# A change to a kernel

A Trainium2 kernel in raw Bass. Each change is traced through the code before it is run; then its result is given, and at the end why.

## The inputs

From the reference program:

~~~python
D_MODEL = 1024
BATCH = 1
SEQ = 256
DEPTH = 1
M_HEADS = 4
M_V_WIDTH = 2 * D_MODEL
M_QK_WIDTH = D_MODEL
M_DV = M_V_WIDTH // M_HEADS
M_DK = M_QK_WIDTH // M_HEADS
M_CHUNK = 128
CONV_K = 4
A_HEADS = D_MODEL // 128
A_DH = 64
A_QK_WIDTH = A_HEADS * 2 * A_DH
A_V_WIDTH = A_HEADS * 2 * A_DH
Q_BLOCK = 128
REL_BUCKETS = 32
REL_MAX_DIST = 128
EPS = 1e-6
SPLITS = (M_QK_WIDTH, M_QK_WIDTH, M_V_WIDTH, M_V_WIDTH, M_V_WIDTH, M_HEADS, M_HEADS,
          A_QK_WIDTH, A_QK_WIDTH, A_V_WIDTH, A_V_WIDTH, D_MODEL, D_MODEL)
N_IN = 3 * M_QK_WIDTH - M_QK_WIDTH + 3 * M_V_WIDTH + 2 * M_HEADS + 2 * A_QK_WIDTH + 2 * A_V_WIDTH + 2 * D_MODEL
GRID_W = 64
CTX_LEN = 256
CONV_WIDTH = D_MODEL // 2
RET_HEADS = 4
RET_HEAD_DIM = (D_MODEL - CONV_WIDTH) // RET_HEADS
RET_WIDTH = RET_HEADS * RET_HEAD_DIM
MIX_WIDTH = CONV_WIDTH + RET_WIDTH
RET_CHUNK = 128
ROPE_BASE = 10000.0
N_EXPERTS = 16
EC_CAPACITY_FACTOR = 2
D_EXPERT = 2 * D_MODEL
RMS_EPS = 1e-6
GN_EPS = 1e-6
def setup_inputs(seed=0):
    out = dict(first_inputs(seed))
    for name, value in second_inputs(seed + 1).items():
        if name != "x":
            out[name + "_2"] = value
    return out
def setup_inputs(seed=0):
    import zlib
    import numpy as np
    out = dict(_drawn_inputs(seed))
    spreads = {}
    factors = {'conv_b': 8.0,
     'lam_q1': 8.0,
     'lam_q2': 8.0,
     'anorm_g': 3.077,
     'post_ffn_g_2': 4.016,
     'conv_b_2': 3.101,
     'ret_norm_g_2': 2.87,
     'b_router_2': 8.0}
    for name, (base, spread) in spreads.items():
        noise = np.random.default_rng([zlib.crc32(name.encode()), seed]).standard_normal(out[name].shape)
        drawn = base * np.exp(spread * noise) if base else spread * noise
        out[name] = __import__('jax').numpy.asarray(drawn.astype(out[name].dtype))
    for name, factor in factors.items():
        out[name] = (out[name] * factor).astype(out[name].dtype)
    return out
~~~

## The kernel

This version passes the check below. Parts that the changes do not touch are left out, as marked.

~~~python
from contextlib import ExitStack
import math
import numpy as np
import concourse.bass as bass
from concourse import mybir
F32 = mybir.dt.float32
F32R = mybir.dt.float32r
ALU = mybir.AluOpType
ACT = mybir.ActivationFunctionType
AX = mybir.AxisListType.X
P = 128
T = 256
NT = T // P
D = 1024
KD = D // P
W = 512
MH, MDV, MDK = 4, 512, 256
AH, ADH = 8, 64
RH, RD = 4, 128
NBUCKET, MAXDIST = 32, 128
NE, CAP, DE = 16, 32, 2048
# ... lines 22 to 29 left out
ROWS, COLS, CONST, EARLY, LATE = {}, {}, {}, {}, {}
def _lay(table, *items):
    at = 0
# ... lines 33 to 36 left out
_lay(ROWS, ("final_g", D), ("ret_norm_g", W), ("b_router", NE), ("decay", 2 * RH), ("lam", 4 * ADH))
# ... lines 38 to 40 left out
_lay(CONST, ("ident", P), ("iota", P), ("causal", P))
# ... lines 42 to 44 left out
def constants():
    one = np.zeros((P, CONST["all"][1]), np.float32)
    def put(a, table, name, v):
        s, n = table[name]
        a[:v.shape[0], s:s + n] = v.reshape(v.shape[0], n)
    p, j = np.arange(P)[:, None], np.arange(P)[None, :]
    put(one, CONST, "ident", (p == j).astype(np.float32))
# ... lines 52 to 83 left out
SLOTS = (
# ... lines 85 to 143 left out
    after = {}
# ... lines 145 to 180 left out
        if h == 3:
            break
    for q in range(4):
        misc[4 + q % 2].append(f"AF{q}")
    for q in range(4):
        misc[4 + q % 2].append(f"CF{q}")
    for q in range(4):
        misc[4 + q % 2].append(f"YF{q}")
    for q in range(4):
        misc[4 + q].append(f"XF{q}")
    misc[6].append("BR2")
    for q in range(2):
        misc[4 + q].append(f"QF{q}")
    for q in range(2):
        misc[4 + q].append(f"KF{q}")
    for q in range(2):
        misc[6 + q].append(f"ST{q}")
    for h in range(RH):
        misc[4 + h % 2].append(f"RS{h}")
    for q in range(2):
        misc[6 + q].append(f"RV{q}")
    for q in range(2):
        misc[4 + q].append(f"RF{q}")
    for t in range(NT):
        misc[6] += [f"H2F{t}0"]
        misc[7] += [f"H2F{t}1"]
        misc[4 + t] += [f"LG{t}"]
    for b in misc:
        uses[b] += misc[b]
    return uses
BANK_USES = _bank_uses()
USE = {name: (b, i) for b, names in BANK_USES.items() for i, name in enumerate(names)}
NCH = 12
E_FIRST = 12
E_PAIRS = 5
LAST_AT = (6, 2)
E_ORDER = (16, 0, 66, 82, "HT", 34, "ring2", "ring0", "WS0", "WS2", 50, 16)
E_PAIR_AT = (66, "ring0", "WS0", 34, 0)
E_PAIR_FREE = (4, 8, 10, 11, 12)
class Order:
    def __init__(self, e, own):
        self.e, self.own, self.n, self.counts, self.behind = e, own, 0, {}, None
    def mark(self, to):
        if to is None:
            self.n += 1
            return self.own, self.n
        if isinstance(to, tuple):
            return to
        self.counts[to.name] = self.counts.get(to.name, 0) + 1
        return to, self.counts[to.name]
def build(nc, dram, out):
    ctx = ExitStack()
    with ctx:
        sems = {}
        def S(name):
            if name not in sems:
                sems[name] = ctx.enter_context(nc.semaphore(name))
            return sems[name]
        FULL = [S(f"full{b}") for b in range(8)]
        FREE = [S(f"free{b}") for b in range(8)]
        def full(name):
            return FULL[USE[name][0]], USE[name][1] + 1
        def free(name):
            return FREE[USE[name][0]], USE[name][1] + 1
        MEM_AT = 16512
        RING_AT, WS_AT, HT_AT, X_AT, ARENA_AT, KEEP_AT = 0, 32, 64, 80, 88, 200
        named = [0]
        def buf(kb, *shape, dtype=F32):
            named[0] += 1
            n = int(np.prod(shape))
            v = nc.alloc_sbuf_tensor_at(f"b{named[0]}", [P, n], dtype, offset=MEM_AT + int(kb * 1024))[:, :]
            if len(shape) == 2:
                return v.rearrange("p (a b) -> p a b", a=shape[0])
            if len(shape) == 3:
                return v.rearrange("p (a b c) -> p a b c", a=shape[0], b=shape[1])
            return v
        def at(kb, *shape, dtype=F32):
            return buf(ARENA_AT + kb, *shape, dtype=dtype)
        kept = [0]
        def small(*shape, dtype=F32):
            n = int(np.prod(shape))
            v = buf(KEEP_AT + kept[0] / KB, *shape, dtype=dtype)
# ... lines 263 to 265 left out
        ps = ctx.enter_context(nc.psum_tensor("ps", [P, 8, W], F32))
# ... lines 267 to 273 left out
        wr, wr2 = small(KD, NE), small(KD, NE)
        SC2C, SH2C, SC8, SH8, brt1, brt2 = small(KD), small(KD), small(8), small(8), small(NE), small(NE)
        brt, table, lg, lgs, lt1, lt2 = small(NE), small(AH), small(2 * RH), small(2 * RH), small(2 * RH), small(2 * RH)
# ... lines 277 to 285 left out
        msq, hsq, mrs, osq = small(NT, 2), small(NT), small(NT), small(NT, 2)
        aff, rmax = small(NT, NE), small(NT)
        ONE = small(NT, CAP)
        over, same, rank = small(NT), small(NT), small(NT)
# ... lines 290 to 295 left out
        ident, iota, causal = (part(const, CONST, n) for n in ("ident", "iota", "causal"))
# ... lines 297 to 304 left out
        QT, KT = at(0, KD, T), at(8, KD, T)
# ... lines 306 to 342 left out
        ACC, FG2, GG2, FJ = buf(HT_AT, NT, D), buf(HT_AT, NT, D), buf(HT_AT + 8, D), [buf(HT_AT + 12 + 2 * i, W) for i in range(2)]
        HD, HTT, YS = at(98, W), at(100, 4, P), at(102, W)
        AFFR, Z, XS, XT, GT = at(106, NT, P), at(107, NT, P), at(108, T), at(109, 2, P), at(110, T)
        junk = [at(106 + i, T) for i in range(4)]
        E_AT = {"HT": HT_AT, "ring0": RING_AT, "ring2": RING_AT + 16, "WS0": WS_AT, "WS2": WS_AT + 16}
        EW = [buf(E_AT[w] if w in E_AT else ARENA_AT + w, 4096) for w in E_ORDER]
        EP = [buf(E_AT[w] if w in E_AT else ARENA_AT + w, 8192) for w in E_PAIR_AT]
        OPERAND = {"H": (HTH, HTL), "HM": (HMH, HML), "HA": (HAH, HAL), "Y": (YTH, YTL), "C": (CTH, CTL),
                   "H2": (HTH, HTL), "MIX": (MXH, MXL)}
        def operand_ready(kind, kp):
            if kind == "MIX":
                return free(f"RF{kp - 2}") if kp >= 2 else (S("v_mixc"), kp + 1)
            if kind in ("H", "C", "H2"):
                return S("v_mod"), {"H": 1, "C": 5, "H2": 9}[kind] + kp
            return free({"HM": "HF", "HA": "AF", "Y": "YF"}[kind] + str(kp))
        def half_done(g):
            s, kp, first, last, step = HALVES[g]
            return full(SLOTS[s][0] + "b") if last else (S("p_half"), HALF_COUNT[g])
        def ring_free(i):
            what, n = LOADS[i]
            if what == "w":
                return S("v_lo"), 2 * n + 2
            if n >= NADA_PE:
                return S("v_ada"), n - NADA_PE + 1
            return full("R1") if n == NADA_PE - 1 else (S("p_ada"), n + 1)
        def landed(what):
            i = LOAD_AT[what]
            return S(f"ring{i % RING}"), 16 * (i // RING + 1)
        def ada_chunk(a):
            if a < 8:
                return "w_ada_2", 0, 4, 1, a
            if a < 16:
                return "w_ada_2", 2 * D, 4, 1, a - 8
            if a < 20:
                return "w_ada", 2 * D, 2, 2, a - 16
            return "w_ada_2", 4 * D, 4, 1, a - 20
        def expert_weight(n):
            if n < E_FIRST:
                return EW[n], (S(f"ew{n}"), 16)
            m, g = (n - E_FIRST) // 2, n % 2
            return EP[m % E_PAIRS][:, g * 4096:(g + 1) * 4096], (S(f"ew{m % E_PAIRS}"), 16 * (m // E_PAIRS + 2))
        def pair_src(n):
            e_, c = n // NCH, n % NCH // 2
            if c < 4:
                w_ = dram["w_gate"] if c < 2 else dram["w_up"]
                return w_[e_, 512 * (c % 2):512 * (c % 2) + 512, :].rearrange("(p b) n -> p (b n)", b=4)
            return dram["w_down"][e_, 1024 * (c - 4):1024 * (c - 4) + 1024, :].rearrange("(p b) n -> p (b n)", b=8)
        def chunk_src(n):
            return pair_src(n)[:, n % 2 * 4096:(n % 2 + 1) * 4096]
        block = ctx.enter_context(nc.Block())
        @block.sync
        def _(e):
            e.dma_start(X, dram["x"].rearrange("(t p) d -> p t d", p=P)).then_inc(S("x_in"), 16)
            def ada0(i, k):
                for s in range(2):
                    c0 = s * D + i * W
                    src = dram["w_ada"][k * P:(k + 2) * P, c0:c0 + W].rearrange("(k p) n -> p k n", p=P)
                    e.dma_start(ADA0[:, i, k:k + 2, s * W:(s + 1) * W], src).then_inc(S(f"ada0_{i}_{k}"), 16)
            def ring_load(i):
                what, n = LOADS[i]
                if i >= RING:
                    e.wait_ge(*ring_free(i - RING))
                if what == "w":
                    s, kp = HALVES[2 * n][0:2]
                    _, _, w, c0, _ = SLOTS[s]
                    src = dram[w][kp * 2 * P:(kp * 2 + 4) * P, c0:c0 + W].rearrange("(k p) n -> p k n", p=P)
                    if i == 0:
                        e.dma_start(ring[0][:, 0:2], src[:, 0:2]).then_inc(S("w_first"), 16)
                        e.dma_start(ring[0][:, 2:4], src[:, 2:4]).then_inc(S("ring0"), 16)
                        return
                    e.dma_start(ring[i % RING], src).then_inc(S(f"ring{i % RING}"), 16)
                else:
                    w, c0, groups, kt, q = ada_chunk(n)
                    src = dram[w][q * kt * P:(q + 1) * kt * P, c0:c0 + groups * W].rearrange("(k p) n -> p k n", p=P)
# ... lines 417 to 452 left out
            pairs = (NE * NCH - E_FIRST) // 2
# ... lines 454 to 460 left out
            for q in range(4):
                bs = slice(2 * (q % 2), 2 * (q % 2) + 2)
                e.dma_start(last_to[:, bs, q // 2, :], last_from[:, bs, q // 2, :]).then_inc(S(f"ew{E_PAIRS + q}"), 16)
            e.wait_ge(S("v_out"), 1)
            e.dma_start(out[0:P, :], FG2[:, 0, :]).then_inc(S("out"), 16)
            for n in range(2):
                e.wait_ge(S("v_out"), n + 2)
                ns = slice(n * W, (n + 1) * W)
                e.dma_start(out[P:T, ns], FG2[:, 1, ns]).then_inc(S("out"), 16)
            e.wait_ge(S("out"), 3 * 16)
        @block.tensor
        def _(e):
# ... lines 473 to 480 left out
            def mm(o, lhsT, rhs, start, stop):
                return e.matmul(o, lhsT, rhs, start=start, stop=stop, skip_group_check=True)
            def flip(o, i):
                k = i.shape[0]
                return e.transpose(o, i, ident[0:k, 0:k])
# ... lines 486 to 491 left out
            def half(g, ts):
                s, kp, first, last, step = HALVES[g]
                name, kind, w, c0, of = SLOTS[s]
# ... lines 495 to 519 left out
                if kind == "N":
                    for t in ts:
                        bank, tok = pair_of(s)[t], slice(t * P, (t + 1) * P)
# ... lines 523 to 529 left out
                else:
                    for kk in range(2):
                        k = 2 * kp + kk
                        for j in range(4):
                            bank, js = pair_of(s)[j // 2], slice(j * P, (j + 1) * P)
# ... lines 535 to 542 left out
            def ada(a):
                w, c0, groups, kt, q = ada_chunk(a)
# ... lines 545 to 606 left out
            def attn_scores(h):
# ... lines 608 to 612 left out
                for m in range(2):
                    r = slice(ADH * m, ADH * (m + 1))
                    mm(ps[:, 4 + m, 0:T], QAT[r, h, P:T], KAT[r, h, :], True, True)
                for m in range(2):
                    r = slice(ADH * m, ADH * (m + 1))
# ... lines 618 to 634 left out
            def states(d):
# ... lines 636 to 638 left out
                for h in range(RH):
                    hs = slice(h * RD, (h + 1) * RD)
# ... lines 641 to 651 left out
            def ret_values(h):
# ... lines 653 to 660 left out
                hs = slice(h * RD, (h + 1) * RD)
# ... lines 662 to 669 left out
            def keep_clock(n, b=1):
                for _ in range(n):
                    mm(ps[:, b, P:T], ident, ident, True, True)
# ... lines 673 to 699 left out
            for g, ts in UNITS:
# ... lines 701 to 765 left out
                if (s, c) == (36, 0):
                    begin("BR2")
                    e.wait_ge(S("v_wr2"), 1)
                    for k in range(KD):
                        ins = mm(ps[0:1, 6, 0:NE], SH2C[:, k:k + 1], wr[:, k, :], k == 0, k == KD - 1)
# ... lines 771 to 800 left out
                if (s, c) == (43, 2):
                    e.wait_ge(S("v_ry"), 1)
                    flip_pair("RF0", RY, 0)
                    flip_pair("RF1", RY, 2)
                for a in ADA_AT.get((s, c), ()):
                    if a < NADA_PE:
                        ada(a)
                if (s, c) in ADA_SUM:
                    ada_sum(ADA_SUM[s, c])
            def h2_flips(t):
                for g in range(2):
                    b = begin(f"H2F{t}{g}")
                    e.wait_ge(S("v_x2"), 2 * t + g + 1)
                    for k in range(4):
                        ins = flip(ps[:, b, k * P:(k + 1) * P], X[:, t, (4 * g + k) * P:(4 * g + k + 1) * P])
                    ins.then_inc(FULL[b], 1)
            def router(t, g):
                b = USE[f"LG{t}"][0]
                e.wait_ge(*free(f"H2F{t}{g}"))
                for k in range(4 * g, 4 * g + 4):
                    ins = mm(ps[:, b, 0:NE], H2T[t][:, k, :], wr2[:, k, :], k == 0, k == KD - 1)
                if g == 1:
                    ins.then_inc(FULL[b], 1)
            e.wait_ge(S("v_wr2"), 1)
            h2_flips(0)
            begin("LG0")
            keep_clock(2, 4)
            router(0, 0)
            router(0, 1)
            h2_flips(1)
            begin("LG1")
            keep_clock(2, 5)
            router(1, 0)
            router(1, 1)
            keep_clock(8, 7)
            def carry(t, nd):
                mm(ps[:, LAST_AT[t] + nd, :], ident, ACC[:, t, nd * W:(nd + 1) * W], True, False)
            for b in range(8):
                e.wait_ge(FREE[b], len(BANK_USES[b]))
# ... lines 840 to 849 stand in the diff
                    e.wait_ge(S("v_gt"), x)
                for t in range(NT):
                    ins = flip(ps[:, 1, T + t * P:T + (t + 1) * P], AFFR[:, t, :])
                ins.then_inc(S("p_row"), 1)
                if x == 0:
                    keep_clock(10, 7)
                e.wait_ge(S("v_one"), x + 1)
                if x:
                    e.wait_ge(S("v_xt"), 2 * x)
                for t in range(NT):
                    for j in range(4):
                        ins = mm(ps[32 * j:32 * j + 32, 0, 0:T].rearrange("p (q l) -> p q l", l=2), ONE[:, t, :],
                                 XC[:, t, j // 2, j % 2], t == 0, t == NT - 1)
                ins.then_inc(S("p_gath"), 1)
                e.wait_ge(S("v_sel2"), x + 1)
                for t in range(NT):
                    ins = flip(ps[:, 1, t * P:(t + 1) * P], Z[:, t, :])
                ins.then_inc(S("p_zt"), 1)
                e.wait_ge(S("a_xs"), x + 1)
                for b in range(2):
                    ins = flip(ps[:, 0, T + b * P:T + (b + 1) * P], XS[:, b::2])
                ins.then_inc(S("p_xt"), 1)
                e.wait_ge(S("v_xt"), 2 * x + 2)
                for c in range(8):
                    j = c % 4
                    if x and c == 0:
                        e.wait_ge(S("a_sg"), x)
                    if x and c == 4:
                        e.wait_ge(S("v_hd"), x)
                    n = x * NCH + c
                    w, landed_ = expert_weight(n)
                    e.wait_ge(*landed_)
                    for b in range(2):
                        for n_ in range(4):
                            ins = mm(ps[32 * n_:32 * n_ + 32, 2 + c // 4, :].rearrange("p (q l) -> p q l", l=4),
                                     XT[:, b, 32 * j:32 * j + 32], hidden(w, b, n_), j == 0 and b == 0, j == 3 and b == 1)
                    ins.then_inc(S("p_use"), 1)
                    if x == NE - 1 and c in (1, 2):
                        e.wait_ge(S("v_acc1"), NE - 1)
                        carry(0, c - 1)
                e.wait_ge(S("v_hd"), x + 1)
                if x:
                    e.wait_ge(S("a_ht"), x)
                for b in range(4):
                    ins = flip(ps[:, 4, b * P:(b + 1) * P], HD[:, b::4])
                ins.then_inc(S("p_ht"), 1)
                e.wait_ge(S("a_ht"), x + 1)
                if x:
                    e.wait_ge(S("a_y"), x)
                for c in range(8, NCH):
                    j = c - 8
                    n = x * NCH + c
                    w, landed_ = expert_weight(n)
                    if n < NE * NCH - 1:
                        e.wait_ge(*landed_)
                    if n == NE * NCH - 1:
# ... lines 906 to 912 stand in the diff
                e.wait_ge(S("v_gt"), x + 1)
                if x == NE - 1:
                    break
                e.wait_ge(S("a_y"), x + 1)
                for t in range(NT):
                    if t == 1:
                        e.wait_ge(S("v_acc0"), x + 1)
                    if t == 0 and x:
                        e.wait_ge(S("v_acc1"), x)
                    for nd in range(2):
                        r = slice(64 * nd, 64 * nd + 64)
                        ins = mm(ps[:, 6 + nd, :], GT[r, t * P:(t + 1) * P], YS[r, :], True, True)
                    ins.then_inc(S(f"p_sc{t}"), 1)
# ... lines 926 to 938 stand in the diff
            last_part(2)
            last_part(3)
            last_sum(1)
        @block.scalar
        def _(e):
            order = Order(e, S("a_own"))
            def act(o, i, f, scale=1.0, bias=0.0, accum=None, to=None):
                if order.behind:
                    e.wait_ge(*order.behind)
                mark = order.mark(to)
                if accum is None:
                    e.activation(o, i, f, bias=bias, scale=scale).then_inc(mark[0], 1)
                else:
                    e.activation(o, i, f, bias=bias, scale=scale, accum_out=accum).then_inc(mark[0], 1)
                order.behind = mark
            def copy(o, i, to=None, scale=1.0):
                act(o, i, ACT.Copy, scale=scale, to=to)
            def hi(g):
                if g >= NHALF:
                    return
                e.wait_ge(*((S("w_first"), 16) if g == 0 else landed(("w", g // 2))))
                if g >= NWS:
                    e.wait_ge(*half_done(g - NWS))
                slot = ring[LOAD_AT["w", g // 2] % RING]
                copy(WHI[g % NWS], slot[:, 2 * (g % 2):2 * (g % 2) + 2, :], to=S("a_hi"))
            def modulate_hi(name, dst, gs, sh):
                q, b = int(name[2]), USE[name][0]
                if q % 2 == 0:
                    e.wait_ge(*full(name))
                    for i in range(2):
                        k = 2 * q + i
                        act(HS[0][:, i * T:(i + 1) * T], ps[:, b, i * T:(i + 1) * T], ACT.Identity, scale=gs[:, k:k + 1],
                            bias=sh[:, k:k + 1], to=free(name) if i else None)
                else:
                    e.wait_ge(*free(name))
                copy(dst[:, 2 * q:2 * q + 2, :].rearrange("p a b -> p (a b)"), HS[q % 2], to=S("a_mod"))
            def turned_hi(name, dst, k):
                b = USE[name][0]
                e.wait_ge(*full(name))
                copy(dst[:, k:k + 2, :].rearrange("p a b -> p (a b)"), ps[:, b, :], to=S("a_turn"))
            def scaled_hi(name, dst, k, g):
                b = USE[name][0]
                e.wait_ge(*full(name))
                for i in range(2):
                    copy(dst[:, k + i, :], ps[:, b, i * T:(i + 1) * T], scale=g[:, k + i:k + i + 1], to=S("a_turn"))
# ... lines 984 to 988 left out
            def columns(name, o, scale=1.0):
                for i in range(2):
                    n = name + "ab"[i]
                    e.wait_ge(*full(n))
                    copy(o[:, 2 * i:2 * i + 2, :].rearrange("p a b -> p (a b)"), ps[:, USE[n][0], :], to=free(n), scale=scale)
            def conv(name, dst, c0, i):
                n = name + "ab"[i]
                e.wait_ge(*full(n))
                for j in range(2):
                    c = c0 + 2 * i + j
                    act(dst[:, c % KD, :], ps[:, USE[n][0], j * T:(j + 1) * T], ACT.Identity, scale=cw[:, 3, c:c + 1],
                        bias=cb[:, c:c + 1], to=S("a_conv"))
            def conv_silu(name, dst, c0):
                for i in range(2):
                    e.wait_ge(*free(name + "ab"[i]))
                two = dst[:, c0 % KD:c0 % KD + 4, :].rearrange("p a b -> p (a b)")
# ... lines 1005 to 1017 left out
            act(cst, cols[:, 0:3 * KD], ACT.Exp, scale=-1.0, to=S("a_cst"))
            e.wait_ge(S("x_in"), 16)
            for t in range(NT):
                act(XJ[:, t, :], X[:, t, :], ACT.Square, accum=csq[:, t:t + 1], to=S("a_xsq"))
            for q in range(4):
                e.wait_ge(*full(f"XT{q}"))
                copy(XTS[:, q, :], ps[:, 2 + q, :], to=free(f"XT{q}"))
            def tokens_hi(q):
                for i in range(2):
                    k = 2 * q + i
                    act(HTH[:, k, :], XTS[:, q, i * T:(i + 1) * T], ACT.Identity, scale=GS[:, k:k + 1], bias=SH[:, k:k + 1],
# ... lines 1029 to 1035 left out
            for g in range(NHALF):
# ... lines 1037 to 1042 left out
                if (s, c) == (2, 1):
                    e.wait_ge(S("v_ls1"), 1)
                    act(lt1, lt1, ACT.Exp, scale=-1.0, to=S("a_ls1"))
# ... lines 1046 to 1048 left out
                    copy(WIF[0], wif, to=S("a_wif"))
                if s in (2, 4, 6, 8):
                    name, dst, c0 = {2: ("Q0", QT, 0), 4: ("K0", KT, 8), 6: ("Q1", QT, 4), 8: ("K1", KT, 12)}[s]
                    if s > 2 and c < 2:
                        conv(name, dst, c0, c)
                    if s == 2 and c > 1:
                        conv(name, dst, c0, c - 2)
# ... lines 1056 to 1060 left out
                if (s, c) == (3, 2):
                    e.wait_ge(S("v_gabs"), 1)
                    act(gt1, gt1, ACT.Exp, scale=-1.0, to=S("a_gabs"))
                if (s, c) == (6, 0):
                    e.wait_ge(S("v_gm"), 1)
                    act(gf, gf, ACT.Exp, scale=-1.0, to=S("a_gf"))
# ... lines 1067 to 1071 left out
                if s in (9, 11) and c == 0:
                    columns(f"QA{(s - 9) // 2}", QAT[:, 2 * (s - 9):2 * (s - 9) + 4, :], scale=ADH ** -0.5)
# ... lines 1074 to 1080 left out
                if 14 <= s < 22 and c == 1:
                    h = s - 14
                    e.wait_ge(*full(f"AV{h}"))
                    copy(HA[:, :, h * P:(h + 1) * P], ps[:, 6, 0:T].rearrange("p (t e) -> p t e", t=NT))
                    act(AJ[:, 0:P], ps[:, 6, 0:P], ACT.Square, accum=assq[:, h:h + 1])
                    act(AJ[:, P:T], ps[:, 6, P:T], ACT.Square, accum=assq[:, AH + h:AH + h + 1], to=free(f"AV{h}"))
                if 13 <= s < 21 and c == 3:
                    h = s - 13
                    e.wait_ge(*full(f"FL{h}"))
                    copy(AT[h % 2], ps[:, USE[f"FL{h}"][0], 0:3 * P], to=free(f"FL{h}"))
                if 12 <= s < 20 and c == 3:
# ... lines 1092 to 1094 left out
                    for m in range(2):
                        act(L[:, m, 0:T], L[:, m, 0:T], ACT.Exp, bias=mx[:, m, 0:1], accum=sm[:, m, 0:1])
                        act(L[:, m, T:T + P], L[:, m, T:T + P], ACT.Exp, bias=mx[:, m, 1:2], accum=sm[:, m, 1:2],
# ... lines 1098 to 1100 left out
                if 19 <= s < 23 and c == 1:
                    n = s - 19
                    for t in range(NT):
                        u = 2 * n + t
                        e.wait_ge(S("v_og"), u + 1)
                        act(TA[u % 3], HM[:, t, n * W:(n + 1) * W], ACT.Square, accum=hssq[:, u:u + 1], to=S("a_hssq"))
# ... lines 1107 to 1121 left out
                if (s, c) == (24, 3):
                    e.wait_ge(S("cx_in"), 16)
                    for t in range(NT):
                        act(CJ, CXN[:, t, :], ACT.Square, accum=csq[:, t:t + 1], to=S("a_xsq"))
# ... lines 1126 to 1134 left out
                if (s, c) == (34, 0):
                    for t in range(NT):
                        e.wait_ge(S("v_x"), t + 1)
                        act(XJ2[:, t, :], X[:, t, :], ACT.Square, accum=xsq[:, 0, t:t + 1], to=S("a_x"))
                if (s, c) == (34, 1):
                    for t in range(NT):
                        e.wait_ge(S("v_x"), NT + t + 1)
                        act(XJ2[:, t, :], X[:, t, :], ACT.Square, accum=xsq[:, 1, t:t + 1], to=S("a_x"))
# ... lines 1143 to 1163 left out
                if (s, c) in ((37, 2), (37, 3), (38, 2), (38, 3)):
                    h = ((37, 2), (37, 3), (38, 2), (38, 3)).index((s, c))
                    act(XI[:, 0, h, :], part(late, LATE, "n1"), ACT.Exp, scale=lgs[:, h:h + 1])
                    act(XI[:, 1, h, :], part(late, LATE, "n2"), ACT.Exp, scale=lgs[:, RH + h:RH + h + 1], to=S("a_xi"))
# ... lines 1168 to 1171 left out
                if (s, c) == (38, 3):
                    for q in range(2):
                        e.wait_ge(*full(f"QF{q}"))
                        copy(QXT[:, 2 * q:2 * q + 2, :].rearrange("p a b -> p (a b)"), ps[:, 4 + q, :], to=free(f"QF{q}"))
                if (s, c) == (39, 0):
                    rows("V2b", lambda t: VX[:, t, :])
                if (s, c) == (39, 2):
                    for q in range(2):
                        e.wait_ge(*full(f"KF{q}"))
                        copy(KXT[:, 2 * q:2 * q + 2, :].rearrange("p a b -> p (a b)"), ps[:, 4 + q, :], to=free(f"KF{q}"),
                             scale=RD ** -0.5)
                if (s, c) in ((39, 3), (40, 0)):
# ... lines 1184 to 1186 left out
                    copy(SF[:, d, :], ps[:, 6 + d, :], to=free(f"ST{d}"))
                if (s, c) == (40, 0):
                    columns("CC", CVC)
                if (s, c) == (41, 1):
                    e.wait_ge(*free("CXb"))
                    for i in range(4):
                        act(CVM[:, i, :], CVU[:, i, :], ACT.Identity, scale=w2[:, 1, i:i + 1], bias=b2[:, i:i + 1], to=S("a_cv"))
                if (s, c) == (41, 2):
                    for t in range(NT):
                        e.wait_ge(*full(f"RV{t}"))
                        copy(RY[:, t, :], ps[:, 6 + t, :], to=free(f"RV{t}"))
# ... lines 1198 to 1202 left out
                if (s, c) == (42, 1):
                    for q in range(2):
                        e.wait_ge(*free("CB" + "ab"[q]))
                        copy(MXH[:, 2 * q:2 * q + 2, :], CVM[:, 2 * q:2 * q + 2, :], to=S("a_mixc"))
            def first_square(t, n):
                name = f"WP{n}" + "ab"[t]
                e.wait_ge(*full(name))
                act(MJ, ps[:, USE[name][0], :], ACT.Square, accum=msq[:, t, n:n + 1], to=S("a_msq"))
            def second_square(t):
                e.wait_ge(S("v_x2"), 2 * t + 2)
                e.wait_ge(*free("WP1b"))
                act(SJ, X[:, t, :], ACT.Square, accum=hsq[:, t:t + 1], to=S("a_hsq"))
            def h2_turned(t):
                for g in range(2):
                    n = f"H2F{t}{g}"
                    e.wait_ge(*full(n))
                    copy(H2T[t][:, 4 * g:4 * g + 4, :], ps[:, USE[n][0], :].rearrange("p (k n) -> p k n", k=4), to=free(n))
            def softmax_exp(t):
                e.wait_ge(S("v_lmax"), t + 1)
                act(aff[:, t, :], aff[:, t, :], ACT.Exp, accum=rmax[:, t:t + 1], to=S("a_aff"))
            act(warm[:, 0:1], warm[:, 0:1], ACT.Exp)
            first_square(0, 0)
            first_square(0, 1)
            first_square(1, 0)
            first_square(1, 1)
            h2_turned(0)
            second_square(0)
            h2_turned(1)
            softmax_exp(0)
            softmax_exp(1)
            act(warm[:, 0:1], warm[:, 0:1], ACT.Silu)
            for x in range(NE):
                e.wait_ge(S("p_gath"), x + 1)
                copy(XS, ps[:, 0, 0:T], to=S("a_xs"))
                e.wait_ge(S("p_use"), x * NCH + 4)
                if x:
                    e.wait_ge(S("v_hd"), x)
                act(HD, ps[:, 2, :], ACT.Silu, to=S("a_sg"))
                e.wait_ge(S("p_ht"), x + 1)
                copy(HTT.rearrange("p a b -> p (a b)"), ps[:, 4, :], to=S("a_ht"))
                if x:
                    e.wait_ge(S("p_sc1"), x)
                if x < NE - 1:
                    e.wait_ge(S("p_use"), (x + 1) * NCH)
# ... lines 1247 to 1256 stand in the diff
        @block.vector
        def _(e):
            order = Order(e, S("v_own"))
            def tt(o, a, b, op, to=None):
                if order.behind:
                    e.wait_ge(*order.behind)
                mark = order.mark(to)
                e.tensor_tensor(o, a, b, op).then_inc(mark[0], 1)
                order.behind = mark
            def ts(o, a, s1, s2, op0, op1=None, to=None):
                if order.behind:
                    e.wait_ge(*order.behind)
                mark = order.mark(to)
                if op1 is None:
                    e.tensor_scalar(o, a, s1, None, op0).then_inc(mark[0], 1)
                else:
                    e.tensor_scalar(o, a, s1, s2, op0, op1).then_inc(mark[0], 1)
                order.behind = mark
            def stt(o, a, s, b, op0, op1, to=None):
                if order.behind:
                    e.wait_ge(*order.behind)
                mark = order.mark(to)
                e.scalar_tensor_tensor(out=o, in0=a, scalar=s, in1=b, op0=op0, op1=op1).then_inc(mark[0], 1)
                order.behind = mark
            def recip(o, a, to=None):
                if order.behind:
                    e.wait_ge(*order.behind)
                mark = order.mark(to)
                e.reciprocal(o, a).then_inc(mark[0], 1)
                order.behind = mark
            def copy(o, a, to=None):
                if order.behind:
                    e.wait_ge(*order.behind)
                mark = order.mark(to)
                e.tensor_copy(o, a).then_inc(mark[0], 1)
                order.behind = mark
# ... lines 1293 to 1372 left out
            copy(crep, cst[:, 0:KD].unsqueeze(2).broadcast_to([P, KD, 32]))
            copy(crep2[:, :, 0:16], cst[:, KD:2 * KD].unsqueeze(2).broadcast_to([P, KD, 16]))
            copy(crep2[:, :, 16:32], cst[:, 2 * KD:3 * KD].unsqueeze(2).broadcast_to([P, KD, 16]), to=S("v_crep"))
# ... lines 1376 to 1380 left out
            def modulation(i):
                e.wait_ge(*full(f"R0{i}"))
                copy(MOD0[i], ps[:, 7, 0:T], to=free(f"R0{i}"))
# ... lines 1384 to 1403 left out
            def conv(name, dst, c0, i):
                for j in ((0, 1), (2,), (3,))[i]:
                    n = name + "ab"[j // 2]
                    c = c0 + j
# ... lines 1408 to 1424 left out
            def ada(a):
                w, c0, groups, kt, q = ada_chunk(a)
# ... lines 1427 to 1484 left out
            for g in range(NHALF):
# ... lines 1486 to 1517 left out
                if (s, c) == (3, 1):
# ... lines 1519 to 1521 left out
                    copy(gf, ps[32:32 + MH, 6, 0:T], to=free("GATE"))
# ... lines 1523 to 1540 left out
                if (s, c) == (7, 1):
                    e.wait_ge(*full("GF"))
                    copy(ccol, ps[:, 6, 0:8].rearrange("p (t h) -> p t h", t=NT))
                    copy(emcol, ps[:, 6, 8:16].rearrange("p (t h) -> p t h", t=NT), to=free("GF"))
                if (s, c) in ((7, 2), (7, 3)):
# ... lines 1546 to 1548 left out
                    for j in range(2):
# ... lines 1550 to 1552 left out
                        copy(ET[:, h, P:2 * P], nm[:, P:2 * P])
# ... lines 1554 to 1560 left out
                if (s, c) == (9, 0):
                    e.wait_ge(*full("R1"))
                    copy(MODT[0], ps[:, 7, :], to=free("R1"))
# ... lines 1564 to 1661 left out
                if (s, c) == (33, 1):
                    v3, v4 = (ps[:, 6 + i, :].rearrange("p (b n j) -> p n b j", b=4, n=4) for i in range(2))
                    e.wait_ge(*full("R3F"))
                    copy(SH2C.rearrange("p (n b) -> p n b", n=2), v3[:, 2:4, :, 0], to=free("R3F"))
                    e.wait_ge(*full("R4F"))
                    copy(SC2C.rearrange("p (n b) -> p n b", n=2), v4[:, 0:2, :, 0], to=free("R4F"))
                    e.wait_ge(S("router_in"), 32)
                    tt(wr2, wr, SC2C.unsqueeze(2).broadcast_to([P, KD, NE]), ALU.mult, to=S("v_wr2"))
                if (s, c) == (36, 2):
                    e.wait_ge(*full("BR2"))
                    tt(brt1[0:1, :], ps[0:1, 6, 0:NE], brt[0:1, :], ALU.add, to=free("BR2"))
# ... lines 1673 to 1798 left out
            def gained(t, n):
                name = f"WP{n}" + "ab"[t]
                e.wait_ge(S("a_msq"), 2 * t + n + 1)
                ns = slice(n * W, (n + 1) * W)
                tt(M[t][:, ns], ps[:, USE[name][0], :], G1[:, ns], ALU.mult, to=free(name))
            def residual(t):
# ... lines 1805 to 1811 left out
                for n in range(2):
                    ns = slice(n * W, (n + 1) * W)
                    stt(X[:, t, ns], M[t][:, ns], v, X[:, t, ns], ALU.mult, ALU.add, to=S("v_x2"))
# ... lines 1815 to 1825 left out
            def logits(t):
# ... lines 1827 to 1830 left out
                stt(a_, ps[:, 4 + t, 0:NE], hsq[:, t:t + 1], brt2, ALU.mult, ALU.add, to=free(f"LG{t}"))
# ... lines 1832 to 1848 left out
            for x in range(NE):
                if x:
                    e.wait_ge(S("p_row"), x)
                    copy(AFFR, aff[:, :, x:x + 1].broadcast_to([P, NT, P]), to=S("v_sel"))
# ... lines 1853 to 1867 left out
                e.wait_ge(S("v_r2"), x + 1)
                for t in range(NT):
                    ins = e.tensor_scalar(ONE[:, t, :], iota[:, 0:CAP], rank[:, t:t + 1], hsq[:, t:t + 1], ALU.is_equal, ALU.mult)
                ins.then_inc(S("v_one"), 1)
                for t in range(NT):
                    ins = e.tensor_scalar(Z[:, t, :], iota, rank[:, t:t + 1], aff[:, t, x:x + 1], ALU.is_equal, ALU.mult)
                ins.then_inc(S("v_sel2"), 1)
                e.wait_ge(S("p_xt"), x + 1)
                four = [v.rearrange("p (j l) -> p l j", l=2).unsqueeze(3).broadcast_to([P, 2, 4, CAP]) for v in (SC8, SH8)]
                xt = XT.rearrange("p b (j n) -> p b j n", j=4)
                e.tensor_tensor(xt, ps[:, 0, T:2 * T].rearrange("p (b j n) -> p b j n", b=2, j=4), four[0], ALU.mult).then_inc(S("v_xt"), 1)
                e.wait_ge(S("v_xt"), 2 * x + 1)
                e.tensor_tensor(xt, xt, four[1], ALU.add).then_inc(S("v_xt"), 1)
                e.wait_ge(S("p_zt"), x + 1)
                if x:
                    e.wait_ge(S("p_sc1"), x)
                e.tensor_copy(GT, ps[:, 1, 0:T]).then_inc(S("v_gt"), 1)
                e.wait_ge(S("a_sg"), x + 1)
                e.wait_ge(S("p_use"), x * NCH + 8)
                if x:
                    e.wait_ge(S("p_ht"), x)
                e.tensor_tensor(HD, HD, ps[:, 3, :], ALU.mult).then_inc(S("v_hd"), 1)
                if x == NE - 1:
                    break
                for t in range(NT):
                    e.wait_ge(S(f"p_sc{t}"), x + 1)
                    a_ = ACC[:, t, :].rearrange("p (n w) -> p n w", n=2)
                    if x == 0:
                        e.tensor_copy(a_, ps[:, 6:8, :]).then_inc(S(f"v_acc{t}"), 1)
                    else:
                        e.wait_ge(S(f"v_acc{t}"), x)
                        e.tensor_tensor(a_, a_, ps[:, 6:8, :], ALU.add).then_inc(S(f"v_acc{t}"), 1)
            order.behind = (S("v_acc1"), NE - 1)
            e.wait_ge(S("gg_in"), 16)
            def final_gain(t, n):
                ns = slice(n * W, (n + 1) * W)
                tt(FG2[:, t, ns], ps[:, LAST_AT[t] + n, :], GG2[:, ns], ALU.mult, to=S("v_fg"))
            def final_mean(t):
# ... lines 1906 to 1912 stand in the diff
                    final_mean(0)
                final_gain(0, n)
            final_mean(1)
            for t in range(NT):
                e.wait_ge(S("g_pow"), 14 + t)
                for ns in (slice(0, D),) if t == 0 else (slice(0, W), slice(W, D)):
                    stt(FG2[:, t, ns], FG2[:, t, ns], osq[:, t, 0:1], X[:, t, ns], ALU.mult, ALU.add, to=S("v_out"))
        @block.gpsimd
        def _(e):
            def load(o, i, name):
                e.dma_start(o, i).then_inc(S(name), 16)
            def power(n, v):
                e.wait_ge(S("v_pow"), n)
                if n > 1:
                    e.wait_ge(S("g_pow"), n - 1)
                else:
                    e.wait_ge(S("g_set"), 3)
                e.tensor_tensor(v, v, gate_pow[:, 0:v.shape[1]], ALU.pow).then_inc(S("g_pow"), 1)
            e.memset(gate_pow, -0.5).then_inc(S("g_set"), 1)
            e.memset(ones, 1.0).then_inc(S("g_set"), 1)
            e.memset(warm, 0.0).then_inc(S("g_set"), 1)
            e.memset(wif, 0.0).then_inc(S("g_wif"), 1)
            power(1, csq)
            e.wait_ge(S("v_lo"), 7)
            load(lg, row("decay").partition_broadcast(P), "few_in")
            load(lam4, row("lam").partition_broadcast(P), "few_in")
            e.wait_ge(S("g_wif"), 1)
            for j in range(2):
                load(wif[:, :, 32 * j:32 * j + MH], dram["w_in"][:, IM + j * MH:IM + (j + 1) * MH].rearrange("(k p) n -> p k n", p=P), "few_in")
            load(early[0:NBUCKET, :], dram["early"][0:NBUCKET, :], "bias_in")
            load(table[0:NBUCKET, :], dram["rel_bias"], "bias_in")
            load(wr, dram["w_router"].rearrange("(k p) n -> p k n", p=P), "router_in")
            load(brt, row("b_router").partition_broadcast(P), "router_in")
# ... lines 1946 to 1988 left out
            load(dram["mods"][5 * D:5 * D + NE].unsqueeze(0), brt1[0:1, :], "brt_out")
            e.wait_ge(S("brt_out"), 16)
            load(brt2, dram["mods"][5 * D:5 * D + NE].partition_broadcast(P), "brt_in")
# ... lines 1992 to 1998 left out
            load(GG2, dram["mods"][4 * D:5 * D].partition_broadcast(P), "gg_in")
            for t in range(NT):
                power(14 + t, osq[:, t, 0:1])
# ... lines 2002 to 2039 left out
def program(nc, arrays):
    dram = {n: nc.dram_tensor(f"in_{n}", v.shape, F32, kind="ExternalInput").ap() for n, v in arrays.items()}
    dram["distances"] = nc.dram_tensor("distances", (AH, 2 * T), F32, kind="Internal").ap()
    dram["toeplitz"] = nc.dram_tensor("toeplitz", (AH, 32, 2 * T), F32, kind="Internal").ap()
    dram["mods"] = nc.dram_tensor("mods", (5 * D + NE,), F32, kind="Internal").ap()
# ... lines 2045 to 2054 left out
~~~

## The check

Each version is built for the chip and then run in the instruction-level simulator with its race detector on. The run must end, and the outputs must be finite and agree with the reference within bounds. A version can fail by a data race, a semaphore race, a deadlock, NaN or inf, wrong values, a read of memory that it has not written, or a refusal by the build. The simulator fills memory that was never written with NaN and refuses most reads of bytes that still belong to an earlier tile.

## Change 1, to the kernel above

~~~diff
--- before.py
+++ after.py
@@ -840,10 +840,14 @@
             XC = X.rearrange("p t (c q g l) -> p t c g q l", c=2, g=2, l=2)
             def hidden(w, b, n):
                 return w.rearrange("p (b c q g l) -> p b c g q l", b=2, c=2, g=2, l=4)[:, b, n // 2, n % 2]
-            def down(x, w, j, b, nd):
-                g = 2 * nd + b % 2
-                return mm(ps[32 * g:32 * g + 32, 0 if x == NE - 1 and nd else 5, :], HTT[:, b, 32 * j:32 * j + 32],
-                          w[:, b * D + nd * W:b * D + (nd + 1) * W], j == 0 and b < 2, j == 3 and b >= 2)
+            def down(w, j, b, o, c0):
+                n = o.shape[-1]
+                return mm(o, HTT[:, b, 32 * j:32 * j + 32], w[:, b * D + c0:b * D + c0 + n], j == 0 and b < 2, j == 3 and b >= 2)
+            def down_last(w, j, b, nd):
+                for q in range(2):
+                    g = 2 * q + b % 2
+                    ins = down(w, j, b, ps[32 * g:32 * g + 32, 5 - 5 * nd, 0:T], nd * W + q * T)
+                return ins
             for x in range(NE):
                 e.wait_ge(S("v_sel"), x + 1)
                 if x:
@@ -906,7 +910,11 @@
                         break
                     for b in range(4):
                         for nd in range(2):
-                            ins = down(x, w, j, b, nd)
+                            g = 2 * nd + b % 2
+                            if x == NE - 1:
+                                ins = down_last(w, j, b, nd)
+                            else:
+                                ins = down(w, j, b, ps[32 * g:32 * g + 32, 5, :], nd * W)
                     ins.then_inc(S("p_use"), 1)
                     if x == NE - 1 and c < 10:
                         carry(1, c - 8)
@@ -926,13 +934,16 @@
             def last_part(q):
                 e.wait_ge(S(f"ew{E_PAIRS + q}"), 32)
                 for b in (2 * (q % 2), 2 * (q % 2) + 1):
-                    ins = down(NE - 1, w, 3, b, q // 2)
+                    ins = down_last(w, 3, b, q // 2)
                 ins.then_inc(S("p_use"), 1)
             def last_sum(nd):
                 e.wait_ge(S("a_y"), NE + nd)
-                r = slice(64 * nd, 64 * nd + 64)
-                for t in range(NT):
-                    mm(ps[:, LAST_AT[t] + nd, :], GT[r, t * P:(t + 1) * P], YS[r, :], False, True).then_inc(S("p_sum"), 1)
+                for i in range(2):
+                    for t in range(NT):
+                        q = (i + t) % 2
+                        r = slice(64 * q, 64 * q + 64)
+                        mm(ps[:, LAST_AT[t] + nd, q * T:(q + 1) * T], GT[r, t * P:(t + 1) * P], YS[r, nd * T:(nd + 1) * T],
+                           False, True).then_inc(S("p_sum"), 1)
             last_part(0)
             last_part(1)
             last_sum(0)
@@ -1247,10 +1258,9 @@
                     copy(YS, ps[:, 5, :], to=S("a_y"))
             for n in range(2):
                 e.wait_ge(S("p_use"), NE * NCH + 1 + 2 * n)
-                r = slice(64 * n, 64 * n + 64)
-                copy(YS[r, :], ps[r, 5 - 5 * n, :], to=S("a_y"))
+                copy(YS[:, n * T:(n + 1) * T], ps[:, 5 - 5 * n, 0:T], to=S("a_y"))
                 for t in range(NT):
-                    e.wait_ge(S("p_sum"), 2 * n + t + 1)
+                    e.wait_ge(S("p_sum"), 4 * n + t + 3)
                     if t:
                         e.wait_ge(S("v_fg"), 2 * n + 1)
                     act(FJ[t], ps[:, LAST_AT[t] + n, :], ACT.Square, scale=D ** -0.5, accum=osq[:, t, n:n + 1], to=S("a_osq"))
@@ -1906,7 +1916,7 @@
                 e.wait_ge(S("a_osq"), NT + t + 1)
                 ts(osq[:, t, 0:1], osq[:, t, 0:1], osq[:, t, 1:2], EPS, ALU.add, ALU.add, to=S("v_pow"))
             for n in range(2):
-                e.wait_ge(S("p_sum"), NT * n + 2)
+                e.wait_ge(S("p_sum"), 4 * n + 4)
                 final_gain(1, n)
                 e.wait_ge(S("a_osq"), NT * n + 1)
                 if n:
~~~

### Trace

1. Hunks in order.
   - PE `down`: takes an explicit output and weight column. New `down_last` writes `ps[32g:32g+32, 5-5*nd, 0:T]` (banks 5 and 0) and reads weight columns `nd*W+q*T`.
   - PE expert loop: the last expert calls `down_last`, the others `down` into bank 5.
   - PE tail: `last_part` calls `down_last`. `last_sum` makes four half-width matmuls per `nd`, with rows `64q`, banks `LAST_AT[t]+nd`, and four `p_sum` increments.
   - Scalar tail: copies all partitions of `0:T` into `YS[:, n*T:(n+1)*T]`, and waits `p_sum >= 4n+t+3`.
   - Vector tail: waits `p_sum >= 4n+4`.

2. `down` for x < 15: `o = ps[32g:32g+32, 5, :]`, n = 512, c0 = nd*512, so the slice is `b*D+nd*W` to `b*D+(nd+1)*W`. Output, weights and flags equal the old ones. For x = 15, b = 3, nd = 1: q = 0 gives g = 1, bank 0, weights 3*1024+512 to 3*1024+768; q = 1 gives g = 3 and weights 3*1024+768 to 4096. The end is exactly 4096, the width of `w`. Shapes agree: the stationary operand has 32 columns, the moving one 256, and the output is 32 by 256.

3. Does a start clear a live partial sum? A start acts on a bank and the quadrants written, as the Trainium skill's PSUM page says. In the last expert, bank 5 quadrant 0 receives only q = 0 with b = 0 and b = 2; quadrant 1 q = 0 with b = 1, 3; quadrant 2 q = 1 with b = 0, 2; quadrant 3 q = 1 with b = 1, 3. Bank 0 repeats this for nd = 1. The flag `j == 0 and b < 2` is true once per bank and quadrant, on its first matmul, and everything later accumulates in the same columns. No clear meets a second group.

4. Are banks 5 and 0 free when the last expert enters? Bank 5 was last read by the scalar copy for x = 14; `e.wait_ge(S("a_y"), x)` with x = 15 covers it. Bank 0 now takes all 128 partitions of columns 0:256. Its readers in x = 15 are `copy(XS, ps[:, 0, 0:T], to=S("a_xs"))`, covered by `a_xs >= 16`, and the vector product on `ps[:, 0, T:2T]`, covered by `v_xt >= 32`. Both waits precede c = 8 on the PE queue, so no reader remains.

5. Weight arrival in the tail: `last_to[:, bs, q//2, :]` delivers two b blocks and one 512-wide half for each part. `last_part(0)` takes b = 0, 1, nd = 0; part 1 takes b = 2, 3, nd = 0; parts 2 and 3 take nd = 1. `down_last` reads both 256-column quarters inside that same half, after `ew{5+q} >= 32`. The local q in `down_last` is separate from the part number. Coverage is exact.

6. Counts of `p_use`: 15*12 + 11 = 191 before the tail. The parts give 192, 193, 194, 195. Scalar waits 193 for n = 0 and 195 for n = 1, after all b for that half. Every partition of columns 0:T is then written, so the widened copy reads no unwritten PSUM. While scalar reads bank 5, PE waits in `last_sum(0)` for `a_y >= 16`: 15 earlier copies plus this one. For n = 1 the value is 17.

7. `YS` overwrites: the n = 0 copy follows `p_sc1 >= 15`, so the x = 14 scatter has finished reading. The n = 1 copy covers elements 256 to 511 on all partitions, while `last_sum(0)` reads only 0 to 255. Even an overlap in time touches disjoint bytes, and scalar has by then waited for `p_sum >= 4`.

8. Do the sums land in the right columns? YS rows 64q to 64q+63 hold output columns `nd*W+q*T` to `nd*W+(q+1)*T`, in two b-parity blocks of 32. The matching `GT[r]` sums those blocks, as the unchanged scatter does with either 64-row half. The destination `q*T:(q+1)*T` in bank `LAST_AT[t]+nd` is the same range. `carry` started the complete 512 columns, so their bits are set and start=False adds to `ACC`. Banks 6, 7 were freed by `v_acc1 >= 15`; banks 2, 3 by `v_hd >= 16`, which also follows `a_sg`.

9. Order inside `last_sum(0)`: (t0, rows 0-63, bank 6), (t1, rows 64-127, bank 2), (t0, rows 64-127, bank 6), (t1, rows 0-63, bank 2). `p_sum` gives 1, 2, 3, 4. Token 0 finishes at 3 and token 1 at 4; scalar waits 3 and 4, and for nd = 1 waits 7 and 8. Vector waits 4 and 8. All increments come from the PE, whose matmuls complete in program order by the TensorE page of the Trainium skill.

10. Is there a row-tile collision? The Trainium skill's PSUM page warns that two row tiles must not write one bank and quadrant at the same time. The neighbours in the list are in different banks. The two writes to bank 6 are separated by a matmul in the second one's own row tile: the third cannot stream before the second has left rows 64-127, and the first completes before the second. The same argument holds for bank 2, where the fourth follows the third and reuses rows 0-63. At the boundary with the next `last_part`, K = 128 goes to bank 0. The interleave keeps the accumulating pairs apart, though how strictly the detector treats row tiles is not printed.

11. Readers against writers: after count 3 scalar reads bank 6 while matmul 4 writes bank 2. After count 4 vector reads bank 2; scalar's token 1 read waits `v_fg >= 1`. Vector's token 0 gain waits `a_osq >= 1`. For n = 1 the values are `v_fg >= 3` and `a_osq >= 3`, on banks 7 and 3. PE writes bank 0 or 7, 3 meanwhile, never the bank being read.

12. Could the tail block? PE needs `a_y` 16, which needs `p_use` 193, already issued. Scalar then needs `p_sum` 4 and `v_fg` 1; vector needs `p_sum` 4 only for that. The second round repeats. No cycle forms. `FG2` overwrites `ACC` only after `p_sum` 4, behind the carries on the PE queue.

13. Forecast: every count, column and bank agrees. The riskiest new access is the pair of half-row sums into one bank. It is closed by `q = (i + t) % 2`, which puts a matmul of the same row tile between them. A pass is expected, with the detector's view of row tiles as the remaining doubt.

Verdict before the run: it passes the check (chance of passing: 85 in 100).

### Result

The version failed with a data race.

~~~text
PsumBankConflict: PSUM bank conflict (core 0): PE WRITE(ps) and the earlier PE WRITE(ps) both use PSUM bank 6, partitions 0-31, and nothing orders them: the earlier instruction is PE instruction #5247 and engine PE is only synchronized with PE instructions through #5246. PSUM collision: two Tensor Engine matmuls from different row tiles (stationary operands at SBUF partitions 0 and 64, tiling mode 64x128) write the same PSUM bank quadrant (partitions 0-127 and 0-127) without ordering. The PE array runs different row tiles of one tiling mode concurrently; on trn2 this is NRT error 1004 (PSUM_COLLISION) at 4 or more fp32 columns per matmul and silently wrong sums at 1-2 columns.
Prior Instruction I-7202 :  PE Matmult wait:S[a_y]>=16 out=[dt.float32@ps_set+3072:[[4096, 128], [1, 256]]] in=[dt.float32@b180_228_set:[[512, 64], [1, 256]], dt.float32@b185_233_set:[[256, 64], [1, 128]]] start_tensor_calc=False stop_tensor_calc=True tile_size=(64, 128) tile_position=(0, 0)  update:S[p_sum]++1
Current Instruction I-7204 :  PE Matmult out=[dt.float32@ps_set+3328:[[4096, 128], [1, 256]]] in=[dt.float32@b180_228_set+32768:[[512, 64], [1, 256]], dt.float32@b185_233_set+16384:[[256, 64], [1, 128]]] start_tensor_calc=False stop_tensor_calc=True tile_size=(64, 128) tile_position=(64, 0)  update:S[p_sum]++1
~~~

## Trying a fix

Both instructions are PE matmuls of `last_sum(0)`. The prior I-7202 waits for `a_y` 16, reads partitions from 0 and writes `ps` from element 3072: bank 6, columns 0:256. The current I-7204 starts at partition 64 and writes from 3328, the bank's other half. They are t = 0 at i = 0 and i = 1. The new line `q = (i + t) % 2` gives one bank two row tiles. Step 10 trusts the matmul between them, but a neighbour in the second row tile does not order the first; queue order is insufficient across row tiles of one tiling mode that write one bank quadrant, even for disjoint columns. Bank 2, and banks 7 and 3 for nd = 1, repeat the slip. PE must wait for both first-round increments, `p_sum` 4 * nd + 2, before the second round. Waiting inside `last_sum` covers all four pairs and keeps the split.

~~~diff
--- before.py
+++ after.py
@@ -940,4 +940,6 @@
                 e.wait_ge(S("a_y"), NE + nd)
                 for i in range(2):
+                    if i:
+                        e.wait_ge(S("p_sum"), 4 * nd + 2)
                     for t in range(NT):
                         q = (i + t) % 2
~~~

The waits ask for counts 2 and 6, reached by the first round of each `last_sum`, so every bank's first row tile has completed before its second starts. Both counted increments precede the wait on PE and the next two follow it, so no deadlock or semaphore race should appear. Scalar's 3, 4, 7, 8 and vector's 4, 8 stay right. The remaining risk is a later fault that this stop hid; a pass is likely. Chance of passing: 90 in 100.

The patched version passed the check.

The run confirms that ordering the two rounds in `last_sum` cures the race and uncovers no further fault; the patched version was not run on a chip. The half-width sums, the widened scalar copy and all counts of the change stay. "PE must wait for both first-round increments" is too strong: the third matmul needs only the first increment, the fourth the second, and separate banks would also do.

## Why change 1 failed

The deciding rule is the one that step 10 quotes from the PSUM page and the message repeats: different row tiles must not write one bank quadrant at the same time, and software has to order them. Before the change, `r = slice(64 * nd, 64 * nd + 64)` kept the sums into each bank to one row half.

Whether a chip would collide is unclear: concurrent writes from different row tiles into one bank quadrant are measured harm, but this spacing, with a matmul of the second tile in between, was not run. In-order start and completion do not by themselves keep such writes apart.

The trace in hindsight. Step 10 went wrong: "the third cannot stream before the second has left rows 64-127, and the first completes before the second." That the first completes before the second holds; that the third waits until the second has left its rows is not shown. The step turned in-order start and completion, plus reuse of a row tile, into a rule that the two writes to a bank cannot overlap.

Its extension to bank 2 is not even the same argument: the matmul in between, the third, shares rows 64–127 with the second, while the fourth's rows 0–63 were last used by the first. The printed loop shows two row halves entering one bank with no wait between them, which sufficed for a data-race forecast. Step 13 then called the interleave the closing line.

The message names only bank 6; the patched version orders the pairs in all four banks. The other recounted figures hold: `p_use` 191 before the tail, 193 and 195, `a_y` 16 and 17.

To carry over. When the stationary operands of matmuls of one tiling mode occupy different row tiles, list the row tiles that write each bank and quadrant, and where two of them share one, order their writes with a semaphore wait or an explicit drain, or give them separate banks. An intervening matmul in one of those row tiles does not order them for the checker.
